# A change to a kernel

A Trainium2 kernel in raw Bass. Each change is traced through the code before it is run; then its result is given, and at the end why.

## The inputs

From the reference program:

~~~python
D_MODEL = 1024
BATCH = 1
SEQ = 1024
DEPTH = 1
DEC_BATCH = 1
DEC_SEQ = 64
PAST_LEN = 512
CHUNK = 64
D_MIX = D_MODEL
D_SSM = D_MIX // 2
D_CONV = D_MIX - D_SSM
SSM_GROUP = 16
N_SSM_GROUPS = D_SSM // SSM_GROUP
SSM_STATE = 64
CONV_WIDTH = 3
CONV_HEADS = 8
D_PROJ = D_SSM + 3 * D_CONV
N_EXPERTS = 64
TOP_K = 6
N_EXPERT_GROUPS = 8
TOPK_GROUPS = 4
D_EXPERT = 256
D_SHARED = D_EXPERT
ROUTED_SCALE = 2.5
MOE_BLOCK = 128
DEEPNORM_ALPHA = (2.0 * DEPTH) ** 0.25
DEEPNORM_BETA = (8.0 * DEPTH) ** -0.25
LN_EPS = 1e-5
RMS_EPS = 1e-6
kernel_name = 'hybrid_s5_shortconv_moe_stream'
~~~

The reference program's inputs, by name, type and shape:

~~~text
x_prompt: float32 [1, 1024, 1024]
x_sample: float32 [1, 64, 1024]
state_ssm_re: float32 [1, 1, 32, 64]
state_ssm_im: float32 [1, 1, 32, 64]
cache_conv: float32 [1, 1, 2, 512]
ln_in_g: float32 [1024]
ln_in_b: float32 [1024]
w_in: float32 [1, 1024, 2048]
lam_re: float32 [1, 32, 64]
lam_im: float32 [1, 32, 64]
log_dt: float32 [1, 32]
ssm_b_re: float32 [1, 32, 64, 16]
ssm_b_im: float32 [1, 32, 64, 16]
ssm_c_re: float32 [1, 32, 16, 64]
ssm_c_im: float32 [1, 32, 16, 64]
ssm_d: float32 [1, 512]
w_glu: float32 [1, 512, 512]
b_glu: float32 [1, 512]
conv_w: float32 [1, 3, 512]
beta_ssm: float32 [1, 512]
beta_conv: float32 [1, 512]
w_out: float32 [1, 1024, 1024]
ln1_g: float32 [1, 1024]
ln1_b: float32 [1, 1024]
w_router: float32 [1, 1024, 64]
router_bias: float32 [1, 64]
w_gate: float32 [1, 64, 1024, 256]
w_up: float32 [1, 64, 1024, 256]
w_down: float32 [1, 64, 256, 1024]
ws_gate: float32 [1, 1024, 256]
ws_up: float32 [1, 1024, 256]
ws_down: float32 [1, 256, 1024]
ln2_g: float32 [1, 1024]
ln2_b: float32 [1, 1024]
~~~

## The kernel

This version passes the check below. Parts that the changes do not touch are left out, as marked.

~~~python
from contextlib import ExitStack
import numpy as np
import concourse.bass as bass
from concourse import mybir
ALU = mybir.AluOpType
ACT = mybir.ActivationFunctionType
F32 = mybir.dt.float32
F32R = mybir.dt.float32r
I32 = mybir.dt.int32
BF16 = mybir.dt.bfloat16
P = 128
D = 1024
KD = D // P
N_PROMPT = 1024
N_SAMPLE = 64
N_TOK = N_PROMPT + N_SAMPLE
N_TILES = (N_TOK + P - 1) // P
LAST_ROWS = N_TOK - (N_TILES - 1) * P
ROWS = N_TILES * P
D_HALF = 512
KH = D_HALF // P
GROUPS = 32
GC = 16
STATE = 64
GT = P // GC
T = 8
NK = N_TOK // T
# ... lines 28 to 31 left out
TOP_K = 6
# ... lines 33 to 44 left out
CW = 384
TOK_CHUNKS = [(0, CW), (CW, CW), (2 * CW, N_TOK - 2 * CW)]
# ... lines 47 to 56 left out
U_WIDE = 3
# ... lines 58 to 67 left out
    def link(ins, sem=own):
        count[sem] = count.get(sem, 0) + 1
        ins.then_inc(sem, 1)
        eng.wait_ge(sem, count[sem])
# ... lines 72 to 82 left out
    def sb(self, name, shape, dt=F32, side=None):
        return self.ctx.enter_context(self.nc.sbuf_tensor(f"{self.stage}_{name}", shape, dt, side=side))
    def ps(self, name, shape, dt=F32):
        return self.ctx.enter_context(self.nc.psum_tensor(f"{self.stage}_{name}", shape, dt))
    def sem(self, name):
        self.sems.append(self.nc.alloc_semaphore(f"{self.stage}_{name}"))
        return self.sems[-1]
# ... lines 90 to 93 left out
def trunk_stage(nc, io, keep, co):
    with ExitStack() as ctx:
# ... lines 96 to 102 left out
        eps = m.sb("eps", [P, 1])
# ... lines 104 to 125 left out
        s_ln, s_par, s_b, s_c = m.sem("ln"), m.sem("par"), m.sem("b"), m.sem("c")
# ... lines 127 to 142 left out
        def _(sp):
# ... lines 144 to 153 left out
            for dst, src in ((lng, io.ln_in_g), (lnb, io.ln_in_b)):
                sp.dma_start(dst[:, :], src.partition_broadcast(P)).then_inc(s_ln, 16)
# ... lines 156 to 188 left out
        def _(act):
# ... lines 190 to 192 left out
            for k, (src, order) in enumerate((
                    (lr, (0, 1)), (li, (0, 1)), (h0, (0, 1)), (h0, (1, 0)))):
                slot = (0, 1, 3, 4)[k]
                for dst, s in dup(rows[:, slot, :], src, order):
                    act.dma_start(dst, s).then_inc(s_par, 16)
            with nc.allow_non_contiguous_dma(reason="a column of step sizes"):
                act.dma_start(ldt[:, :], io.log_dt.rearrange("a g -> g a")).then_inc(s_par, 16)
            def stats_of(i):
# ... lines 201 to 203 left out
                act.activation(neg[:, i:i + 1], sums[:, i:i + 1], ACT.Copy, scale=-1.0 / D).then_inc(s_neg, 1)
# ... lines 205 to 207 left out
            def std(i):
                act.wait_ge(s_square, i + 1)
                act.activation(rs[:, i:i + 1], squares[:, i:i + 1], ACT.Sqrt, bias=eps[:, 0:1],
                               scale=1.0 / D).then_inc(s_std, 1)
# ... lines 212 to 223 left out
            def u_out(n):
                ch, c = u_parts[n]
                lo, ln = TOK_CHUNKS[ch]
                act.wait_ge(s_u, n + 1)
                dst = ut[:, c % U_WIDE, :].rearrange("p (s k) -> p k s", s=T)
                if c >= U_WIDE and ch == 0:
                    act.wait_ge(co.s_uout[c - U_WIDE], 16)
                act.activation(dst[:, lo // T:(lo + ln) // T, :],
                               pu[:, n % 3, 0:ln].rearrange("p (k s) -> p k s", s=T), ACT.Copy).then_inc(s_uact, 1)
# ... lines 233 to 248 left out
            act.activation(co.decay[:, :], t[:, 1, :], ACT.Exp, scale=float(T)).then_inc(s_mag, 1)
# ... lines 250 to 306 left out
        def _(pe):
# ... lines 308 to 317 left out
            def u_part(n):
                ch, c = u_parts[n]
                lo, ln = TOK_CHUNKS[ch]
                pe.wait_ge(co.s_wl, c + 1)
                pe.wait_ge(s_low, min(6 * (ch + 1), 2 * N_TILES))
# ... lines 323 to 326 left out
                for j, (a, b) in enumerate(terms):
                    mm = pe.matmul(pu[:, n % 3, 0:ln], a, b, start=(j == 0), stop=(j == len(terms) - 1))
                mm.then_inc(s_u, 1)
# ... lines 330 to 355 left out
        def _(v):
            link = chain(v, s_v)
            tt, ts, stt = v.tensor_tensor, v.tensor_scalar, v.scalar_tensor_tensor
            def low(i):
                w = P if i < N_TILES - 1 else LAST_ROWS
                for half in range(2):
# ... lines 362 to 364 left out
                    tt(co.hT_l[at], pst[:, n % 3, :, 0:w], co.hT_h[at].bitcast(F32), ALU.subtract).then_inc(s_low, 1)
            def low_w(i):
                v.wait_ge(co.s_wh, i + 1)
                tt(co.win_l[:, i % SPLIT_RING, :, :], co.win[:, i % IN_RING, :, :],
                   co.win_h[:, i % SPLIT_RING, :, :].bitcast(F32), ALU.subtract).then_inc(co.s_wl, 1)
# ... lines 370 to 388 left out
            v.sem_inc(s_rows, 1)
# ... lines 390 to 477 left out
            v.sem_inc(s_bsw, 1)
# ... lines 479 to 488 left out
def mixing_stage(nc, io, keep, co):
    with ExitStack() as ctx:
# ... lines 491 to 516 left out
        sb = m.ps("ssm", [P, 4, 512])
        misc = m.ps("misc", [P, 512])
        s_small, s_const = m.sem("small"), m.sem("const")
# ... lines 520 to 542 left out
        def _(sp):
# ... lines 544 to 555 left out
            with nc.allow_non_contiguous_dma(reason="per-channel rows"):
                sp.dma_start(cacheT[:, :, 0], io.cache_conv[0, 0, 0].rearrange("(c p) -> p c", p=P)).then_inc(s_small, 16)
                sp.dma_start(cacheT[:, :, 1], io.cache_conv[0, 0, 1].rearrange("(c p) -> p c", p=P)).then_inc(s_small, 16)
                for k in range(3):
                    sp.dma_start(taps[:, :, k], io.conv_w[0, k].rearrange("(c p) -> p c", p=P)).then_inc(s_small, 16)
            sp.dma_start(dd[:, :, :], io.ssm_d[0].rearrange("(g c) -> g c", c=GC).partition_broadcast(GC)).then_inc(s_small, 16)
# ... lines 562 to 592 left out
            sp.wait_ge(s_cvout, 16 * 4 * KH)
            sp.wait_ge(s_yout, 16 * T * KH)
            sp.wait_ge(s_ycout, 16 * KH)
        @block.scalar
        def _(act):
# ... lines 598 to 603 left out
            for kind, c in order:
                if kind in column and IN_TILES.index((kind, c)) + 2 < len(IN_TILES):
                    high(IN_TILES.index((kind, c)) + 2)
                if kind in ("v", "gb"):
                    for (lo, ln) in TOK_CHUNKS:
# ... lines 609 to 611 left out
                        if kind == "v":
                            dst = v_sb[:, lo:lo + ln]
                            if c and lo == 0:
                                act.wait_ge(s_cv, c)
                        else:
                            dst = gb[:, lo:lo + ln]
                            if c and lo == 0:
                                act.wait_ge(s_ycout, 16 * c)
                        act.activation(dst, src, ACT.Copy).then_inc(s_pact, 1)
# ... lines 621 to 637 left out
        def _(pool):
# ... lines 639 to 648 left out
            pool.wait_ge(s_small, 16 * 6)
# ... lines 650 to 683 left out
        def _(pe):
            pn = 0
            for kind, c in order:
                if kind in column:
                    i = IN_TILES.index((kind, c))
                    pe.wait_ge(co.s_wl, i + 1)
                    for lo, ln in TOK_CHUNKS:
# ... lines 691 to 694 left out
                        for j, (a, b) in enumerate(terms):
                            mm = pe.matmul(proj[:, pn % 3, 0:ln], a, b, start=(j == 0), stop=(j == len(terms) - 1))
                        mm.then_inc(s_proj, 1)
# ... lines 698 to 706 left out
                if kind == "S":
                    pe.wait_ge(s_c, c + 1)
                    for h in range(2):
                        for q in range(4):
                            gi = 4 * h + q
                            mm = pe.matmul(sb[0:GC, 2 + h, q * P:(q + 1) * P], co.bb[:, GT * c + gi, :],
                                           c1[:, gi, 0:T * GC], start=True, stop=True)
                    mm.then_inc(s_k, 1)
                    pe.wait_ge(s_bt, 6 * (c + 1))
                    pe.wait_ge(s_uin, 16 * T * (c + 1))
                    for j, (g0, gn) in enumerate(TRIPLES):
# ... lines 718 to 725 left out
                        for q in range(gn):
                            mm = pe.matmul(sb[:, b, q * NK:(q + 1) * NK], btsw[:, g0 + q, :], u[:, g0 + q, :],
                                           start=True, stop=True)
                        mm.then_inc(s_bu, 1)
                if kind == "Y":
                    pe.wait_ge(s_toep, 16 * T * (c + 1))
                    pe.wait_ge(s_rot, c + 1)
                    for j, (g0, gn) in enumerate(TRIPLES):
                        for q in range(gn):
# ... lines 735 to 737 left out
                            mm = pe.matmul(o, c2[:, gi, :], hs[:, gi, :], start=False, stop=True)
                        mm.then_inc(s_y, 1)
            pe.wait_ge(s_fin, KH)
            for k in range(2):
                pe.matmul(misc[0:GROUPS, k * P:(k + 1) * P], fin[:, k, 0, :], keep.ident[:, :], start=True, stop=False)
                mm = pe.matmul(misc[0:GROUPS, k * P:(k + 1) * P], fin[:, k, 1, :], swap[:, :], start=False, stop=True)
            mm.then_inc(s_finp, 1)
        @block.vector
        def _(v):
            link = chain(v, s_v)
            tt, ts, stt = v.tensor_tensor, v.tensor_scalar, v.scalar_tensor_tensor
            v.wait_ge(s_small, 16 * 6)
# ... lines 750 to 842 left out
            def low_w(i):
                v.wait_ge(co.s_wh, i + 1)
                tt(co.win_l[:, i % SPLIT_RING, :, :], co.win[:, i % IN_RING, :, :],
                   co.win_h[:, i % SPLIT_RING, :, :].bitcast(F32), ALU.subtract).then_inc(co.s_wl, 1)
            low_w(U_FIRST + 1)
            for kind, c in order:
                if kind in column and IN_TILES.index((kind, c)) + 2 < len(IN_TILES):
                    low_w(IN_TILES.index((kind, c)) + 2)
# ... lines 851 to 861 left out
def output_stage(nc, io, keep, rt):
    with ExitStack() as ctx:
        m = Pools(nc, ctx, "out")
        w = Names()
        w.eps = m.sb("eps", [P, 2])
        w.rr = m.sb("rr", [P, N_TILES, 2])
        with ExitStack() as early:
            a = Pools(nc, early, "out")
            w.out_raw = a.sb("wo_raw", [P, KD, D], F32, "right")
        with ExitStack() as early:
            a = Pools(nc, early, "out")
            w.out_l, w.out_h = (a.sb(n, [P, KD, D], F32R, "right") for n in ("wo_l", "wo_h"))
        rt.raw_up = rt.pool.sb("raw_up", [P, UP_SLOTS, 2, KD, D_EXP], F32, "right")
        rt.raw_dn = rt.pool.sb("raw_dn", [P, DN_SLOTS, 2, D], F32, "right")
        project_stage(nc, io, keep, w, rt)
def project_stage(nc, io, keep, w, rt):
    with ExitStack() as ctx:
        m = Pools(nc, ctx, "proj")
        gT, ycT = keep.gT, keep.ycT
        lng, lnb = rt.raw_dn[:, 0, 0, :], rt.raw_dn[:, 0, 1, :]
        in_h, in_l = m.sb("in_h", [P, 2, KD, P], F32R), m.sb("in_l", [P, 2, KD, P], F32R)
        res = m.sb("res", [P, D])
        x, ax = rt.raw_dn[:, down_slot(0), :, :], rt.raw_dn[:, down_slot(1), :, :]
        w_rt = m.sb("w_rt", [P, KD, N_EXP])
# ... lines 886 to 889 left out
        NE, NG = N_EXP, N_EGRP
# ... lines 891 to 898 left out
        spare = keep.small[:, :]
# ... lines 900 to 902 left out
        bias, base = spare[:, (TOP_K + 4) * NE:(TOP_K + 5) * NE], m.sb("base", [P, NE])
# ... lines 904 to 913 left out
        dst = m.sb("dst", [P, N_TILES, TOP_K], I32)
        eo, jo, over, before = (m.sb(n, [P, 1]) for n in ("eo", "jo", "over", "before"))
        whole, uslot, odd, both, in0, in1 = (m.sb(n, [P, 1]) for n in ("whole", "uslot", "odd", "both", "in0", "in1"))
# ... lines 917 to 919 left out
        with ExitStack() as gate:
            ga = Pools(nc, gate, "glu")
            gn = ga.sb("gn", [P, KH, N_TOK])
# ... lines 923 to 929 stand in the diff
            ra = Pools(nc, raws, "raw")
# ... lines 931 to 948 stand in the diff
        s_tok, s_acc = [m.sem("tok0"), m.sem("tok1")], [m.sem("acc0"), m.sem("acc1")]
        s_inh, s_inl, s_po, s_z, s_zd, s_std, s_neg, s_x = (
            m.sem(n) for n in ("inh", "inl", "po", "z", "zd", "std", "neg", "x"))
# ... lines 952 to 954 left out
        s_bias, s_const = m.sem("bias"), m.sem("const")
        s_mask, s_rank, s_key, s_dst, s_count, s_put = (
            m.sem(n) for n in ("mask", "rank", "key", "dst", "count", "put"))
        s_hot, s_order, s_idx = m.sem("hot"), m.sem("order"), m.sem("idx")
        s_at, s_eo, s_t, s_lists, s_turned = (m.sem(n) for n in ("at", "eo", "t", "lists", "turned"))
# ... lines 960 to 966 stand in the diff
        def added(n):
            return (KH - 1) * (n // KH) + n % KH
        def chunk_of(q):
            return q * P // CW
        def rows_of(q):
            return LAST_ROWS if q == LAST else P
        def tile_of(q):
            return slice(q % N_TILES * P, q % N_TILES * P + rows_of(q))
        @block.sync
        def _(sp):
# ... lines 977 to 985 left out
            def prefetch(e):
                if e >= 2:
                    sp.wait_ge(rt.up_in[e % 2], 32 * (e // 2) + 32 * (e % 2))
                for side, src in enumerate((io.w_gate, io.w_up)):
                    sp.dma_start(rt.raw_up[:, e, side, :, :],
# ... lines 991 to 997 stand in the diff
                sp.dma_start(beta[:, KH:KD], io.beta_conv[0].rearrange("(c p) -> p c", p=P)).then_inc(s_small, 16)
            for k in range(KD):
                sp.dma_start(w.out_raw[:, k, :], io.w_out[0, k * P:(k + 1) * P, :]).then_inc(s_wo[k], 16)
                if k % 2:
                    c = k // 2
                    sp.dma_start(ycT[:, c, 0:N_TOK], io.yc[c * P:(c + 1) * P, :]).then_inc(s_yc[c], 16)
            sp.dma_start(res[:, :], io.resid[0:P, :]).then_inc(s_res, 16)
# ... lines 1005 to 1014 stand in the diff
            for k in range(2):
                sp.dma_start(dn_raw[:, k, :], io.ws_down[0, k * P:(k + 1) * P, :]).then_inc(s_wd, 16)
            for i in range(1, N_TILES):
# ... lines 1018 to 1020 left out
            sp.sem_inc(rt.up_in[1], 32)
            sp.sem_inc(rt.down_in[1], 16)
# ... lines 1023 to 1036 left out
        def _(act):
            def gelu(ch, c):
                lo, ln = TOK_CHUNKS[ch]
                steps = slice(lo // T, (lo + ln) // T)
                act.wait_ge(s_y[c], 16)
                act.activation(gn[:, c, lo:lo + ln].rearrange("p (k s) -> p s k", s=T),
                               gT[:, c, 0:N_TOK].rearrange("p (s k) -> p s k", s=T)[:, :, steps],
                               ACT.Gelu_apprx_tanh).then_inc(s_gelu, 1)
            def sigmoid(n):
                ch, mo = glu[n]
                lo, ln = TOK_CHUNKS[ch]
                act.wait_ge(s_glu, n + 1)
                if n >= 2:
                    act.wait_ge(s_mix, n - 1)
                act.activation(sig[:, n % 2, 0:ln], pl[:, n % 4, 0:ln], ACT.Sigmoid,
                               bias=bglu[:, mo:mo + 1]).then_inc(s_sig, 1)
            def square(n):
                ch, mo = glu[n]
                lo, ln = TOK_CHUNKS[ch]
                act.wait_ge(s_mix, n + 1)
                if n >= 3:
# ... lines 1058 to 1063 stand in the diff
                               scale=beta[:, k:k + 1]).then_inc(s_who, 1)
            def shared_high(j):
                raw, hi, _ = SHARED[j]
                if j < N_UP:
                    act.wait_ge(s_wi, 32)
# ... lines 1069 to 1078 stand in the diff
                    for c in range(KH):
                        act.wait_ge(s_yc[c], 16)
                if N_TILES + 2 > q >= 2:
                    act.wait_ge(s_po, 2 * (q - 1))
                elif q >= N_TILES + 2:
                    act.wait_ge(s_up, q - N_TILES - 1)
                if q >= N_TILES:
                    act.wait_ge(s_xt, 2 * (q - N_TILES + 1))
                n = rows_of(q)
                for part, src in enumerate((gT, ycT)):
# ... lines 1089 to 1096 stand in the diff
                                   ACT.Copy).then_inc(s_xt, 1)
            def normalise(i):
                act.wait_ge(s_zd, i + 1)
                act.activation(rs[:, 0:1], mv[:, 1:2], ACT.Sqrt, bias=w.eps[:, 1:2]).then_inc(s_std, 1)
                act.wait_ge(s_zd, i + 1)
                act.activation(rs[:, 1:2], mv[:, 0:1], ACT.Copy, scale=-1.0).then_inc(s_neg, 1)
# ... lines 1103 to 1133 left out
            act.wait_ge(s_ready, 1)
            for ch, c in passes:
                gelu(ch, c)
            act.wait_ge(s_small, 48)
            for n in range(len(glu)):
                sigmoid(n)
                if n:
                    square(n - 1)
                if n < KD:
# ... lines 1143 to 1153 stand in the diff
                if i >= 2:
                    gate(i - 2)
                in_high(i + 1)
# ... lines 1157 to 1163 stand in the diff
            turned(LAST - 1)
            normalise(LAST)
            silu(0)
# ... lines 1167 to 1185 left out
        def _(pool):
            link = chain(pool, s_pool)
            bound = pool.to_reg(SLOT_ROWS - 1)
            link(pool.memset(ssq[:, :, N_TOK:], 0.0))
            link(pool.memset(ones[:, :], 1.0))
# ... lines 1191 to 1205 stand in the diff
            link(pool.iota(dst[:, 0, :], pattern=[[0, TOP_K]], base=0, channel_multiplier=1))
            link(pool.tensor_copy(row[:, :], dst[:, 0, :]))
            link(pool.memset(sel[:, NE:], BIG))
# ... lines 1209 to 1217 left out
            def put(i):
                pool.wait_ge(s_dst, i + 1)
                for k in range(TOP_K):
# ... lines 1221 to 1229 stand in the diff
            pool.wait_ge(s_put, 16 * TOP_K * N_TILES)
            pool.indirect_dma_start(out=lists.rearrange("p s w -> p (s w)"), out_offset=None,
                                    in_=io.slots.rearrange("(r s) w -> r (s w)", s=P),
# ... lines 1233 to 1245 left out
        def _(pe):
            def split_product(out, a, b, free):
                (ah, al), (bh, bl) = a, b
                terms = [(s[:, k, :], t[:, k, free]) for k in range(ah.shape[1])
                         for s, t in ((ah, bh), (ah, bl), (al, bh))]
# ... lines 1251 to 1272 stand in the diff
            def project(i, h):
                n = 2 * i + h
                pe.wait_ge(s_inl, i + 1)
                if n == 0:
                    pe.wait_ge(s_wlo, KD)
                if n < 2:
                    pe.wait_ge(s_sig, len(glu) - 2 + 2 * n)
                if n >= 2:
                    pe.wait_ge(s_z, n - 1)
                for part in range(2):
                    ks = slice(KH * part, KH * (part + 1))
                    mm = split_product(po[:, n % 2, part, :], (in_h[:, i % 2, ks, :], in_l[:, i % 2, ks, :]),
                                       (w.out_h[:, ks, :], w.out_l[:, ks, :]), slice(512 * h, 512 * (h + 1)))
                mm.then_inc(s_po, 1)
            def turn_x(i):
                pe.wait_ge(s_x, i + 1)
                for h in range(2):
                    if i:
                        pe.wait_ge(s_xt, 2 * (i - 1) + h + 1)
                    for k in range(4):
                        tr = pe.transpose(pt[:, h, k * P:(k + 1) * P], x[:, i % 2, (4 * h + k) * P:(4 * h + k + 1) * P],
                                          keep.ident[:, :])
                    tr.then_inc(s_tr, 1)
            def route(i):
# ... lines 1297 to 1301 left out
                for k in range(KD):
                    src = (gT, ycT)[k // KH]
                    mm = pe.matmul(pm[:, 0:NE], src[:, k % KH, i * P:(i + 1) * P], w_rt[:, k, :], start=(k == 0),
                                   stop=(k == KD - 1))
                mm.then_inc(s_rl, 1)
# ... lines 1307 to 1313 stand in the diff
                mm = pe.matmul(pg[:, 0:NE], upper[:, :], mask_b[:, i, :], start=True, stop=(i == 0))
                for j in range(i):
                    mm = pe.matmul(pg[:, 0:NE], ones_b[:, :], mask_b[:, j, :], start=False, stop=(j == i - 1))
                mm.then_inc(s_rank, 1)
            def count():
                pe.wait_ge(s_mask, N_TILES)
                pe.wait_ge(s_xt, 2 * N_TILES)
                for j in range(N_TILES):
                    mm = pe.matmul(pt[:, 0, 0:NE], ones_b[:, :], mask_b[:, j, :], start=(j == 0),
                                   stop=(j == N_TILES - 1))
                mm.then_inc(s_count, 1)
            def up(j):
                q = N_TILES + j
                pe.wait_ge(s_inl, q + 1)
                if j == 0:
                    pe.wait_ge(s_wls, N_UP)
# ... lines 1330 to 1333 left out
                split_product(po[:, 0, j % 2, :], (in_h[:, q % 2, :, :], in_l[:, q % 2, :, :]), (w.in_h, w.in_l),
                              slice(0, 2 * D_EXP)).then_inc(s_up, 1)
            def turn_hid(j):
# ... lines 1337 to 1341 left out
                for k in range(2):
                    tr = pe.transpose(pm[:, 128 + k * P:128 + (k + 1) * P], hid[:, k * P:(k + 1) * P], keep.ident[:, :])
                tr.then_inc(s_ht, 1)
            def down(j):
# ... lines 1346 to 1348 left out
                else:
                    pe.wait_ge(s_z, 2 * N_TILES)
                    pe.wait_ge(s_wls, len(SHARED))
                for h in range(2):
                    mm = split_product(po[:, 1, h, :], (hid_h, hid_l), (w.dn_h, w.dn_l), slice(512 * h, 512 * (h + 1)))
                mm.then_inc(s_pd, 1)
# ... lines 1355 to 1358 left out
            def turn_tables():
                pe.wait_ge(s_eo, 1)
                for k, col in enumerate((in0, in1, uslot, dslot)):
                    tr = pe.transpose(pt[0:1, 0, k * P:(k + 1) * P], col[:, 0:1], keep.ident[:, :])
                tr.then_inc(s_t, 1)
            def turn_lists():
                pe.wait_ge(s_lists, 16)
# ... lines 1366 to 1383 stand in the diff
            rank(LAST - 6)
            route(LAST - 1)
            turn_hid(0)
# ... lines 1387 to 1407 left out
        def _(v):
            link = chain(v, s_v)
            tt, ts, stt = v.tensor_tensor, v.tensor_scalar, v.scalar_tensor_tensor
            def in_low(q):
                n = rows_of(q)
                for part, src in enumerate((gT, ycT)):
                    ks = slice(KH * part, KH * (part + 1))
                    v.wait_ge(s_inh, 2 * q + part + 1)
                    low = tt(in_l[:, q % 2, ks, 0:n], src[:, :, tile_of(q)], in_h[:, q % 2, ks, 0:n].bitcast(F32),
                             ALU.subtract)
                low.then_inc(s_inl, 1)
            def total(i, h):
                n = 2 * i + h
                cols = slice(512 * h, 512 * (h + 1))
# ... lines 1422 to 1429 left out
                link(stt(out=z, in0=po[:, n % 2, 0, :], scalar=w.rr[:, i, 0:1], in1=res[:, cols],
                         op0=ALU.mult, op1=ALU.add))
                link(stt(out=z, in0=po[:, n % 2, 1, :], scalar=w.rr[:, i, 1:2], in1=z, op0=ALU.mult, op1=ALU.add), s_z)
# ... lines 1433 to 1435 left out
            def norm(i):
                v.wait_ge(s_std, i + 1)
                v.wait_ge(s_neg, i + 1)
                link(v.reciprocal(rs[:, 0:1], rs[:, 0:1]))
# ... lines 1440 to 1445 left out
            def choose_groups(i):
# ... lines 1447 to 1450 left out
                link(tt(sel[:, 0:NE], sc[:, i % 2, :], bias, ALU.add))
# ... lines 1452 to 1462 left out
            def choose_experts(i):
# ... lines 1464 to 1469 left out
                v.sem_inc(s_mask, 1)
# ... lines 1471 to 1474 left out
                link(v.reciprocal(wsum[:, :], wsum[:, :]))
# ... lines 1476 to 1491 left out
            def hid_low(j):
                v.wait_ge(s_hh, j + 1)
                tt(hid_l[:, :, :], pm[:, 128:384].rearrange("p (k t) -> p k t", k=2), hid_h[:, :, :].bitcast(F32),
                   ALU.subtract).then_inc(s_hl, 1)
            def spread(kind, k):
# ... lines 1497 to 1499 left out
                link(v.reciprocal(many[:, k:k + 1], many[:, k:k + 1]))
                link(ts(same, same, 0.5, many[:, k:k + 1], ALU.subtract, ALU.mult))
                link(tt(kind, kind, same, ALU.mult))
            def diagonal(out, values):
                link(tt(cmp[0:NE, :], values[0:NE, :], keep.ident[0:NE, 0:NE], ALU.mult))
                link(v.reduce_sum(out[0:NE, :], cmp[0:NE, :], axis=mybir.AxisListType.X))
            def order_experts():
# ... lines 1507 to 1510 left out
                link(ts(nblk, nblk, ROUND, None, ALU.subtract))
# ... lines 1512 to 1530 left out
            def block_rows():
# ... lines 1532 to 1539 left out
                link(tt(jo[:, :], row[:, 0:1], before[:, :], ALU.subtract))
# ... lines 1541 to 1549 left out
            def block_counts():
                for slot, n in ((uslot, UP_SLOTS), (dslot, DN_SLOTS), (odd, 2)):
                    link(ts(whole[:, :], eo[:, :], 1.0 / n, 0.5 / n - 0.5, ALU.mult, ALU.add))
                    link(ts(whole[:, :], whole[:, :], ROUND, None, ALU.add))
                    link(ts(whole[:, :], whole[:, :], ROUND, None, ALU.subtract))
# ... lines 1555 to 1568 left out
            def mixed(n):
                ch, mo = glu[n]
                lo, ln = TOK_CHUNKS[ch]
                v.wait_ge(s_sig, n + 1)
                tt(gT[:, mo, lo:lo + ln], gn[:, mo, lo:lo + ln], sig[:, n % 2, 0:ln], ALU.mult).then_inc(s_mix, 1)
            def add_square(n):
                ch, mo = glu[n]
                lo, ln = TOK_CHUNKS[ch]
                v.wait_ge(s_sq, n + 1)
                if mo:
                    if n >= 2:
                        v.wait_ge(s_added, added(n - 1))
                    tt(ssq[:, 0, lo:lo + ln], ssq[:, 0, lo:lo + ln], sq[:, n % 2, 0:ln], ALU.add).then_inc(s_added, 1)
            def out_low(k):
# ... lines 1583 to 1590 stand in the diff
                    add_square(n - 1)
                if n < KD:
# ... lines 1593 to 1601 stand in the diff
                if i >= 3:
# ... lines 1603 to 1612 stand in the diff
            choose_experts(LAST - 2)
            in_low(LAST + 2)
            norm(LAST)
            hidden(0)
# ... lines 1617 to 1658 left out
def expert_stage(nc, io, keep, rt):
    with ExitStack() as ctx:
        m = Pools(nc, ctx, "moe")
        raw_up, raw_dn = rt.raw_up, rt.raw_dn
        up_h, up_l = m.sb("up_h", [P, 2, 2, KD, D_EXP], F32R), m.sb("up_l", [P, 2, 2, KD, D_EXP], F32R)
        idx_g, idx_s = m.sb("idx_g", [P, 2], I32), m.sb("idx_s", [P, 2], I32)
        xg = m.sb("xg", [P, 2, D])
        x_h, x_l = m.sb("x_h", [P, 2, KD, P], F32R), m.sb("x_l", [P, 2, KD, P], F32R)
# ... lines 1667 to 1672 left out
        eps, warm = m.sb("eps", [P, 1]), m.sb("warm", [P, 1])
# ... lines 1674 to 1689 left out
        s_lng, s_lnb, s_eps, s_sum, s_mean, s_square, s_neg, s_std, s_y, s_out, s_v = (
            m.sem(n) for n in ("lng", "lnb", "eps", "sum", "mean", "square", "neg", "std", "y", "out", "vch"))
# ... lines 1692 to 1697 left out
        total = [piece(t) for t in range(N_TILES)]
        lng, lnb = piece(12), piece(13)
        y_tail = [first_acc[N_TILES - 1], total[N_TILES - 1]]
# ... lines 1701 to 1731 left out
        def _(sp):
            def gate_up(e, slot, odd, until):
                expert = entry(sp, ORDER, e, N_EXP - 1)
                wait(sp, up_l_done, until)
                sp.sem_inc(sp_go, 1)
                wait(sp, up_in[odd], e * 16 + 16 * odd)
                sp.sem_inc(sp_go, 1)
# ... lines 1739 to 1741 left out
            def down(e, slot, odd, until):
                expert = entry(sp, ORDER, e, N_EXP - 1)
                wait(sp, dn_l_done, until)
                sp.sem_inc(sp_go, 1)
                wait(sp, down_in[odd], e * 8 + 8 * odd)
                sp.sem_inc(sp_go, 1)
# ... lines 1748 to 1773 left out
            sp.sem_inc(sp_go, 1)
# ... lines 1775 to 1777 left out
            sp.sem_inc(sp_go, 1)
# ... lines 1779 to 1784 left out
            sp.sem_inc(sp_go, 1)
            for i in range(N_TILES):
                sp.dma_start(total[i], io.acc[1][i * P:(i + 1) * P, :]).then_inc(s_x[i], 16)
                if EARLY <= i + EARLY - 1 < N_TILES:
                    load_first(i + EARLY - 1)
            for i in range(N_TILES):
                sp.wait_ge(s_y, i + 1)
                if i < N_TILES - 1:
                    sp.dma_start(io.out_y_p[0, i * P:(i + 1) * P, :], total[i]).then_inc(s_out, 16)
                else:
                    sp.dma_start(io.out_y_s[0], total[i][0:LAST_ROWS, :]).then_inc(s_out, 16)
            sp.wait_ge(s_out, 16 * N_TILES)
        @block.scalar
        def _(act):
# ... lines 1799 to 1806 left out
            def up_high_first(n, par, entries):
# ... lines 1808 to 1810 left out
                act.sem_inc(act_go, 1)
                wait(act, up_in[1], in1 * 2)
                act.sem_inc(act_go, 1)
# ... lines 1814 to 1838 left out
            def down_high(n, par, entries):
# ... lines 1840 to 1842 left out
                act.sem_inc(act_go, 1)
                wait(act, down_in[1], in1)
                act.sem_inc(act_go, 1)
                act.activation(dn_h[:, :, :], raw_dn[:, bass.ds(slot, 1), :, :].rearrange("p a k n -> p (a k) n"),
                               ACT.Copy).then_inc(dn_h_done, 1)
            def tail_high(n, k):
# ... lines 1849 to 1851 left out
                act.sem_inc(act_go, 1)
                wait(act, down_in[1], in1)
                act.sem_inc(act_go, 1)
# ... lines 1855 to 1896 left out
            act.sem_inc(act_go, 1)
            y_tail_out(second, 0, p_tr[:, :, :])
            y_tail_out(last, 1, p_dn[:, :, :])
            for i in range(N_TILES):
                act.wait_ge(s_sum, i + 1)
                act.activation(first_acc[i], total[i], ACT.Identity, accum_out=sums[:, i:i + 1]).then_inc(s_mean, 1)
                act.wait_ge(s_mean, i + 1)
                act.activation(neg[:, i:i + 1], sums[:, i:i + 1], ACT.Copy, scale=-1.0 / D).then_inc(s_neg, 1)
# ... lines 1905 to 1908 left out
                act.activation(rs[:, i:i + 1], squares[:, i:i + 1], ACT.Sqrt, bias=eps[:, 0:1],
                               scale=1.0 / D).then_inc(s_std, 1)
        @block.gpsimd
        def _(pool):
            bound = pool.to_reg(N_TOK - 1)
            def gather(n, par):
# ... lines 1915 to 1918 left out
                pool.sem_inc(go, 1)
# ... lines 1920 to 1922 left out
            def scatter(n, par):
# ... lines 1924 to 1926 left out
                pool.sem_inc(go, 1)
# ... lines 1928 to 1931 left out
            def scatter_tail(n, par, k, src):
                wait(pool, y_act, n + 1)
                pool.sem_inc(go, 1)
                wait(pool, added[par], dma_count(n - 2, par))
                pool.sem_inc(go, 1)
# ... lines 1937 to 1950 left out
            pool.memset(eps[:, :], LN_EPS).then_inc(s_eps, 1)
# ... lines 1952 to 1963 left out
        def _(pe):
            def up(n, par):
# ... lines 1966 to 1970 left out
                for i, (x, w) in enumerate(terms):
                    mm = pe.matmul(p_gu[:, par, :].rearrange("p (a n) -> p a n", a=2), x, w, start=(i == 0), stop=(i == len(terms) - 1))
                mm.then_inc(up_done, 1)
            def down(n, par):
# ... lines 1975 to 1977 left out
                for h in range(2):
# ... lines 1979 to 1981 left out
                    for i, (a, w) in enumerate(terms):
                        mm = pe.matmul(p_dn[:, h, :], a, w, start=(i == 0), stop=(i == len(terms) - 1))
                mm.then_inc(down_done, 1)
# ... lines 1985 to 2013 left out
            def down_tail(n, par, k, out):
                pe.wait_ge(tail_l_done, k + 1)
                wait(pe, hidl_done, n + 1)
                for h in range(2):
# ... lines 2018 to 2020 left out
                    for i, (a, w) in enumerate(terms):
                        mm = pe.matmul(out[:, h, :], a, w, start=(i == 0), stop=(i == len(terms) - 1))
                mm.then_inc(down_done, 1)
# ... lines 2024 to 2035 left out
        def _(v):
# ... lines 2037 to 2055 left out
            def hid_low(n, par):
                wait(v, hidh_done, n + 1)
                wait(v, down_done, n)
                tt(hid_l[:, :, :], p_ht[:, 0:2 * P].rearrange("p (k t) -> p k t", k=2),
                   hid_h[:, :, :].bitcast(F32), ALU.subtract).then_inc(hidl_done, 1)
            def hid_tail_low(n, k):
                wait(v, hidh_done, n + 1)
                tt(hid_split(x_l, k), p_ht[:, 0:2 * P].rearrange("p (k t) -> p k t", k=2),
                   hid_split(x_h, k).bitcast(F32), ALU.subtract).then_inc(hidl_done, 1)
            def down_low(n, par, slot):
                wait(v, dn_h_done, n + 1)
                tt(dn_l[:, :, :], raw_dn[:, bass.ds(slot, 1), :, :].rearrange("p a k n -> p (a k) n"),
                   dn_h[:, :, :].bitcast(F32), ALU.subtract).then_inc(dn_l_done, 1)
# ... lines 2069 to 2084 left out
            def tail_low(n, k):
                slot = entry(v, DOWN, n, DN_SLOTS - 1)
                v.wait_ge(tail_h_done, k + 1)
                tt(tail_split(up_l, k), raw_dn[:, bass.ds(slot, 1), :, :].rearrange("p a k n -> p (a k) n"),
                   tail_split(up_h, k).bitcast(F32), ALU.subtract).then_inc(tail_l_done, 1)
# ... lines 2090 to 2109 left out
            for i in range(N_TILES + 2):
                if i < N_TILES:
                    v.wait_ge(s_x[i], 32)
                    tt(total[i], total[i], first_acc[i], ALU.add).then_inc(s_sum, 1)
                if i >= 2:
                    affine(i - 2)
def build(nc, args):
    io = Names()
    io.x_prompt, io.x_sample, io.state_ssm_re = args["x_prompt"], args["x_sample"], args["state_ssm_re"]
    io.state_ssm_im, io.cache_conv, io.ln_in_g = args["state_ssm_im"], args["cache_conv"], args["ln_in_g"]
    io.ln_in_b, io.w_in, io.lam_re = args["ln_in_b"], args["w_in"], args["lam_re"]
    io.lam_im, io.log_dt, io.ssm_b_re = args["lam_im"], args["log_dt"], args["ssm_b_re"]
    io.ssm_b_im, io.ssm_c_re, io.ssm_c_im = args["ssm_b_im"], args["ssm_c_re"], args["ssm_c_im"]
    io.ssm_d, io.w_glu, io.b_glu = args["ssm_d"], args["w_glu"], args["b_glu"]
    io.conv_w, io.beta_ssm, io.beta_conv = args["conv_w"], args["beta_ssm"], args["beta_conv"]
    io.w_out, io.ln1_g, io.ln1_b = args["w_out"], args["ln1_g"], args["ln1_b"]
    io.w_router, io.router_bias, io.w_gate = args["w_router"], args["router_bias"], args["w_gate"]
    io.w_up, io.w_down, io.ws_gate = args["w_up"], args["w_down"], args["ws_gate"]
    io.ws_up, io.ws_down, io.ln2_g = args["ws_up"], args["ws_down"], args["ln2_g"]
    io.ln2_b, io.out_y_p, io.out_y_s = args["ln2_b"], args["out_y_p"], args["out_y_s"]
    io.out_ssm_re_p, io.out_ssm_im_p, io.out_conv_p = args["out_ssm_re_p"], args["out_ssm_im_p"], args["out_conv_p"]
    io.out_ssm_re_s, io.out_ssm_im_s, io.out_conv_s = args["out_ssm_re_s"], args["out_ssm_im_s"], args["out_conv_s"]
    def dram(name, shape):
        return nc.dram_tensor(name, shape, F32, kind="Internal").ap()
    io.resid = dram("resid", (ROWS, D))
    io.ud = dram("ud", (D_HALF, N_TOK))
    io.yd = dram("yd", (D_HALF, N_TOK))
    io.yc = dram("yc", (D_HALF, N_TOK))
    io.slots = dram("slots", (SLOT_ROWS, 2))
    io.tok = dram("tok", (ROWS, D))
    io.acc = [dram("acc0", (ROWS, D)), dram("acc1", (ROWS, D))]
    with ExitStack() as ctx:
        m = Pools(nc, ctx, "keep")
        keep = Names()
        keep.ident = m.sb("ident", [P, P])
        keep.small = m.sb("small", [P, 8 * P])
        with ExitStack() as moe:
# ... lines 2147 to 2155 left out
            with ExitStack() as first:
# ... lines 2157 to 2177 left out
                co.s_uout = [f.sem(f"uout{c}") for c in range(KH)]
# ... lines 2179 to 2206 left out
        args[name] = nc.dram_tensor(f"{name}_dram", shape, _mybir.dt.from_np(_np.dtype("float32")),
                                    kind="ExternalOutput").ap()
# ... lines 2209 to 2211 left out
~~~

## The check

Each version is built for the chip and then run in the instruction-level simulator with its race detector on. The run must end, and the outputs must be finite and agree with the reference within bounds. A version can fail by a data race, a semaphore race, a deadlock, NaN or inf, wrong values, a read of memory that it has not written, or a refusal by the build. The simulator fills memory that was never written with NaN and refuses most reads of bytes that still belong to an earlier tile.

## Change 1, to the kernel above

~~~diff
--- before.py
+++ after.py
@@ -923,7 +923,7 @@
             w_glu = ga.sb("w_glu", [P, KH, D_HALF])
             bglu = ga.sb("bglu", [P, KH])
             beta = ga.sb("beta", [P, KD])
-            sig, sq = ga.sb("sig", [P, 2, CW]), ga.sb("sq", [P, 2, CW])
+            sig, sq, sqy = (ga.sb(n, [P, 2, CW]) for n in ("sig", "sq", "sqy"))
             ssq = ga.sb("ssq", [P, 2, ROWS])
             ones = ga.sb("ones", [P, 1])
         with ExitStack() as raws:
@@ -931,18 +931,18 @@
             in_raw, dn_raw = ra.sb("wi", [P, KD, 2 * D_EXP]), ra.sb("wd", [P, 2, D])
         w.in_l, w.dn_l = m.sb("wi_l", [P, KD, 2 * D_EXP], F32R), m.sb("wd_l", [P, 2, D], F32R)
         w.in_h, w.dn_h = m.sb("wi_h", [P, KD, 2 * D_EXP], F32R), m.sb("wd_h", [P, 2, D], F32R)
-        sqt = keep.small[:, 0:CW]
         po = m.ps("po", [P, 2, 2, 512])
         pt = m.ps("pt", [P, 2, 512])
         pg = m.ps("pg", [P, 512])
         pm = m.ps("pm", [P, 512])
         pl = po[:, :, :, :].rearrange("p a b n -> p (a b) n")
-        s_wg, s_small, s_ready = m.sem("wg"), m.sem("small"), m.sem("ready")
+        s_wg = [m.sem(f"wg{k}") for k in range(KH)]
+        s_small, s_ready = m.sem("small"), m.sem("ready")
         s_y, s_yc = [m.sem(f"y{c}") for c in range(KH)], [m.sem(f"yc{c}") for c in range(KH)]
         s_wo = [m.sem(f"wo{k}") for k in range(KD)]
         s_wi, s_wd = m.sem("wi"), m.sem("wd")
         s_gelu, s_glu, s_sig, s_mix, s_sq, s_added = (m.sem(n) for n in ("gelu", "glu", "sig", "mix", "sq", "added"))
-        s_ysq, s_ss, s_rt = m.sem("ysq"), m.sem("ss"), m.sem("rt")
+        s_ysq, s_yadd, s_ss, s_rt = m.sem("ysq"), m.sem("yadd"), m.sem("ss"), m.sem("rt")
         s_who, s_wlo, s_whs, s_wls = (m.sem(n) for n in ("who", "wlo", "whs", "wls"))
         s_ln, s_v, s_pool = m.sem("ln"), m.sem("vch"), m.sem("poolch")
         s_res, s_alpha, s_ax = (m.sem(n) for n in ("res", "alpha", "ax"))
@@ -960,7 +960,11 @@
         block = ctx.enter_context(nc.Block())
         LAST = N_TILES - 1
         glu = [(ch, mo) for ch in range(len(TOK_CHUNKS)) for mo in range(KH)]
-        passes = [(ch, c) for c in range(KH) for ch in (0, 1)] + [(2, c) for c in range(KH)]
+        N_CH = len(TOK_CHUNKS)
+        passes = [(ch, c) for c in range(KH) for ch in range(N_CH)]
+        y_parts = [(c, lo, ln) for c in range(KH) for lo, ln in TOK_CHUNKS]
+        SUMS = 3
+        groups = [slice(N_TILES // SUMS * g, N_TILES // SUMS * (g + 1)) for g in range(SUMS)]
         SHARED = [tuple(t[:, 2 * k:2 * k + 2, :] for t in (in_raw, w.in_h, w.in_l)) for k in range(KD // 2)]
         SHARED += [tuple(t[:, k, :] for t in (dn_raw, w.dn_h, w.dn_l)) for k in range(2)]
         N_UP = KD // 2
@@ -991,7 +995,7 @@
                                  src[0, e].rearrange("(p k) n -> p k n", p=P)).then_inc(rt.up_in[e % 2], 16)
             for c in range(KH):
                 sp.dma_start(gT[:, c, 0:N_TOK], io.yd[c * P:(c + 1) * P, :]).then_inc(s_y[c], 16)
-            sp.dma_start(w_glu[:, :, :], io.w_glu[0].rearrange("(k p) n -> p k n", p=P)).then_inc(s_wg, 16)
+                sp.dma_start(w_glu[:, c, :], io.w_glu[0, c * P:(c + 1) * P, :]).then_inc(s_wg[c], 16)
             with nc.allow_non_contiguous_dma(reason="per-channel rows"):
                 sp.dma_start(bglu[:, :], io.b_glu[0].rearrange("(c p) -> p c", p=P)).then_inc(s_small, 16)
                 sp.dma_start(beta[:, 0:KH], io.beta_ssm[0].rearrange("(c p) -> p c", p=P)).then_inc(s_small, 16)
@@ -1005,10 +1009,9 @@
             sp.dma_start(lng[:, :], io.ln1_g[0].partition_broadcast(P)).then_inc(s_ln, 16)
             sp.dma_start(lnb[:, :], io.ln1_b[0].partition_broadcast(P)).then_inc(s_ln, 16)
             sp.dma_start(w_rt[:, :, :], io.w_router[0].rearrange("(k p) n -> p k n", p=P)).then_inc(s_wr, 16)
-            sp.wait_ge(s_ysq, 1)
             sp.dma_start(bias, io.router_bias[0].partition_broadcast(P)).then_inc(s_bias, 16)
             sp.wait_ge(s_wlo, KD)
-            sp.wait_ge(s_ss, 1)
+            sp.wait_ge(s_ss, SUMS)
             for half, src in enumerate((io.ws_gate, io.ws_up)):
                 sp.dma_start(in_raw[:, :, D_EXP * half:D_EXP * (half + 1)],
                              src[0].rearrange("(k p) n -> p k n", p=P)).then_inc(s_wi, 16)
@@ -1058,6 +1061,13 @@
                     act.wait_ge(s_added, added(n - 2))
                 dst = ssq[:, 0, lo:lo + ln] if mo == 0 else sq[:, n % 2, 0:ln]
                 act.activation(dst, gT[:, mo, lo:lo + ln], ACT.Square).then_inc(s_sq, 1)
+            def square_y(n):
+                c, lo, ln = y_parts[n]
+                act.wait_ge(s_yc[c], 16)
+                if n >= N_CH + 2:
+                    act.wait_ge(s_yadd, n - N_CH - 1)
+                dst = sqy[:, n % 2, 0:ln] if c else ssq[:, 1, lo:lo + ln]
+                act.activation(dst, ycT[:, c, lo:lo + ln], ACT.Square).then_inc(s_ysq, 1)
             def out_high(k):
                 act.wait_ge(s_wo[k], 16)
                 act.activation(w.out_h[:, k, :], w.out_raw[:, k, :], ACT.Copy,
@@ -1069,10 +1079,10 @@
                 else:
                     act.wait_ge(s_wd, 32)
                 act.activation(hi, raw, ACT.Copy).then_inc(s_whs, 1)
-            def row_scales():
-                act.wait_ge(s_ss, 1)
-                act.activation(w.rr[:, :, :].rearrange("p a b -> p (a b)"), pg[:, 0:2 * N_TILES], ACT.Sqrt,
-                               bias=w.eps[:, 0:1], scale=1.0 / D_HALF).then_inc(s_rt, 1)
+            def row_scales(g):
+                act.wait_ge(s_ss, g + 1)
+                act.activation(w.rr[:, groups[g], :], pg[:, 0:2 * N_TILES].rearrange("p (a b) -> p a b", b=2)[:, groups[g], :],
+                               ACT.Sqrt, bias=w.eps[:, 0:1], scale=1.0 / D_HALF).then_inc(s_rt, 1)
             def in_high(q):
                 if q < N_TILES:
                     act.wait_ge(s_mix, KH * (chunk_of(q) + 1))
@@ -1089,8 +1099,6 @@
                     act.activation(in_h[:, q % 2, KH * part:KH * (part + 1), 0:n], src[:, :, tile_of(q)],
                                    ACT.Copy).then_inc(s_inh, 1)
             def turned(i):
-                if i == 0:
-                    act.wait_ge(s_ysq, 1)
                 for h, dst_t in enumerate((gT, ycT)):
                     act.wait_ge(s_tr, 2 * i + h + 1)
                     act.activation(dst_t[:, :, i * P:(i + 1) * P], pt[:, h, :].rearrange("p (k t) -> p k t", k=4),
@@ -1143,11 +1151,18 @@
                     out_high(n)
                 if n == KD:
                     in_high(0)
+                if n >= KD:
+                    square_y(2 * n - len(glu))
+                    square_y(2 * n - len(glu) + 1)
+                elif n >= KH:
+                    square_y(n - KH)
             square(len(glu) - 1)
             residual(0)
             for i in range(N_TILES):
                 if i >= 2:
                     turned(i - 2)
+                if 1 <= i < SUMS:
+                    row_scales(i)
                 if i:
                     normalise(i - 1)
                     residual(i)
@@ -1157,7 +1172,7 @@
                 if i:
                     scaled(i - 1)
                 else:
-                    row_scales()
+                    row_scales(0)
                 if 2 <= i < 2 + len(SHARED):
                     shared_high(i - 2)
             in_high(LAST + 2)
@@ -1191,15 +1206,6 @@
             link(pool.memset(w.eps[:, 0:1], RMS_EPS))
             link(pool.memset(w.eps[:, 1:2], LN_EPS))
             pool.sem_inc(s_ready, 1)
-            for c in range(KH):
-                pool.wait_ge(s_yc[c], 16)
-                for lo, ln in TOK_CHUNKS:
-                    total = ssq[:, 1, lo:lo + ln]
-                    y = ycT[:, c, lo:lo + ln]
-                    link(pool.tensor_tensor(sqt[:, 0:ln] if c else total, y, y, ALU.mult))
-                    if c:
-                        link(pool.tensor_tensor(total, total, sqt[:, 0:ln], ALU.add))
-            pool.sem_inc(s_ysq, 1)
             link(pool.memset(ones_b[:, :], 1.0))
             link(pool.affine_select(out=upper[:, :], in_=ones_b[:, :], compare_op=ALU.is_gt, fill=0.0, base=0,
                                     pattern=[[1, P]], channel_multiplier=-1))
@@ -1221,9 +1227,6 @@
                     pool.indirect_dma_start(out=io.slots, in_=pay[:, i, k, :], in_offset=None,
                                             out_offset=bass.IndirectOffsetOnAxis(ap=dst[:, i, k:k + 1], axis=0),
                                             bounds_check=bound, oob_is_err=False).then_inc(s_put, 16)
-            for j, (raw, hi, lo) in enumerate(SHARED):
-                pool.wait_ge(s_whs, j + 1)
-                pool.tensor_tensor(lo, raw, hi.bitcast(F32), ALU.subtract).then_inc(s_wls, 1)
             for i in range(N_TILES):
                 put(i)
             pool.wait_ge(s_at, 1)
@@ -1251,22 +1254,33 @@
                 for i, (s, t) in enumerate(terms):
                     mm = pe.matmul(out, s, t, start=(i == 0), stop=(i == len(terms) - 1))
                 return mm
+            def gate_products_first():
+                lo, ln = TOK_CHUNKS[0]
+                for k in range(KH):
+                    pe.wait_ge(s_wg[k], 16)
+                    pe.wait_ge(s_gelu, passes.index((0, k)) + 1)
+                    for mo in range(KH):
+                        mm = pe.matmul(pl[:, mo, 0:ln], w_glu[:, k, mo * P:(mo + 1) * P], gn[:, k, lo:lo + ln],
+                                       start=(k == 0), stop=(k == KH - 1))
+                        if k == KH - 1:
+                            mm.then_inc(s_glu, 1)
             def gate_product(n):
                 ch, mo = glu[n]
                 lo, ln = TOK_CHUNKS[ch]
-                if n >= 4:
-                    pe.wait_ge(s_sig, n - 3)
+                pe.wait_ge(s_sig, n - 3)
                 for k in range(KH):
                     if mo == 0:
                         pe.wait_ge(s_gelu, passes.index((ch, k)) + 1)
                     mm = pe.matmul(pl[:, n % 4, 0:ln], w_glu[:, k, mo * P:(mo + 1) * P], gn[:, k, lo:lo + ln],
                                    start=(k == 0), stop=(k == KH - 1))
                 mm.then_inc(s_glu, 1)
-            def square_sums():
-                pe.wait_ge(s_ysq, 1)
+            def square_sums(g):
+                pe.wait_ge(s_yadd, len(y_parts) - N_CH)
                 pe.wait_ge(s_added, added(len(glu) - 1))
+                if g:
+                    pe.wait_ge(s_rt, g)
                 for part in range(2):
-                    for i in range(N_TILES):
+                    for i in range(N_TILES)[groups[g]]:
                         mm = pe.matmul(pg[:, 2 * i + part:2 * i + part + 1], ssq[:, part, i * P:(i + 1) * P], ones[:, :],
                                        start=True, stop=True)
                 mm.then_inc(s_ss, 1)
@@ -1307,7 +1321,7 @@
             def rank(i):
                 if i == 0:
                     pe.wait_ge(s_const, 1)
-                    pe.wait_ge(s_rt, 1)
+                    pe.wait_ge(s_rt, SUMS)
                 else:
                     pe.wait_ge(s_key, i)
                 pe.wait_ge(s_mask, i + 1)
@@ -1366,18 +1380,22 @@
                 for k in range(2):
                     tr = pe.transpose(pt[:, 1, k * P:(k + 1) * P], lists[:, :, k], keep.ident[:, :])
                 tr.then_inc(s_turned, 1)
-            pe.wait_ge(s_wg, 16)
-            for n in range(len(glu)):
+            gate_products_first()
+            for n in range(KH, len(glu)):
                 gate_product(n)
             for i in range(N_TILES):
                 project(i, 0)
                 if i == 0:
-                    square_sums()
+                    square_sums(0)
+                if i == 1:
+                    square_sums(2)
                 if i >= 2:
                     route(i - 2)
                 if i >= 7:
                     rank(i - 7)
                 project(i, 1)
+                if i == 0:
+                    square_sums(1)
                 if i:
                     turn_x(i - 1)
             up(0)
@@ -1583,8 +1601,21 @@
                 v.wait_ge(s_who, k + 1)
                 stt(out=w.out_l[:, k, :], in0=w.out_raw[:, k, :], scalar=beta[:, k:k + 1],
                     in1=w.out_h[:, k, :].bitcast(F32), op0=ALU.mult, op1=ALU.subtract).then_inc(s_wlo, 1)
+            def add_square_y(n):
+                c, lo, ln = y_parts[n]
+                v.wait_ge(s_ysq, n + 1)
+                if c:
+                    if n >= 2 * N_CH:
+                        v.wait_ge(s_yadd, n - 2 * N_CH + 1)
+                    tt(ssq[:, 1, lo:lo + ln], ssq[:, 1, lo:lo + ln], sqy[:, n % 2, 0:ln], ALU.add).then_inc(s_yadd, 1)
+            def shared_low(j):
+                raw, hi, lo = SHARED[j]
+                v.wait_ge(s_whs, j + 1)
+                tt(lo, raw, hi.bitcast(F32), ALU.subtract).then_inc(s_wls, 1)
+            def scale_rows(g):
+                v.wait_ge(s_rt, g + 1)
+                link(v.reciprocal(w.rr[:, groups[g], :], w.rr[:, groups[g], :]))
             v.wait_ge(s_ready, 1)
-            v.wait_ge(s_gelu, len(passes))
             for n in range(len(glu)):
                 mixed(n)
                 if n:
@@ -1593,9 +1624,13 @@
                     out_low(n)
                 if n == KD:
                     in_low(0)
+                if n >= KD:
+                    add_square_y(2 * n - len(glu))
+                    add_square_y(2 * n - len(glu) + 1)
+                elif n >= KH:
+                    add_square_y(n - KH)
             add_square(len(glu) - 1)
-            v.wait_ge(s_rt, 1)
-            link(v.reciprocal(w.rr[:, :, :], w.rr[:, :, :]))
+            scale_rows(0)
             for i in range(N_TILES):
                 if i:
                     total(i - 1, 1)
@@ -1603,10 +1638,14 @@
                     choose_experts(i - 3)
                 if i:
                     norm(i - 1)
+                if 1 <= i < SUMS:
+                    scale_rows(i)
                 total(i, 0)
                 in_low(i + 1)
                 if i >= 2:
                     choose_groups(i - 2)
+                if 3 <= i < 3 + len(SHARED):
+                    shared_low(i - 3)
                 if i >= 7:
                     place(i - 7)
             total(LAST, 1)
~~~

### Trace

1. Hunks in order.
- Allocation: `sqy` [P,2,384] joins the `gate` pool, between `sq` and `ssq`.
- `sqt` (columns 0:384 of `keep.small`) goes; `s_wg` becomes four semaphores; `s_yadd` is new.
- `passes` becomes c-major over three chunks; `y_parts` (12), `SUMS`=3 and `groups` (0:3, 3:6, 6:9) are new.
- sync: `w_glu` is loaded per c; the `s_ysq` wait before `bias` goes; `s_ss` is awaited at 3.
- scalar: `square_y`, `row_scales(g)`; `turned(0)` loses its `s_ysq` wait.
- gpsimd: the squares of `ycT` and the shared-weight low parts go.
- tensor: `gate_products_first`, `square_sums(g)`, and `rank(0)` waits `s_rt` 3.
- vector: `add_square_y`, `shared_low`, `scale_rows`; the `s_gelu` wait goes.

2. Layout. Does `sqy` push anything out or under live data? Gate bytes per partition: gn 17408, w_glu 8192, bglu 16, beta 32, sig 3072, sq 3072, sqy 3072, ssq 9216, ones 4: 44084. The same base then holds in_raw+dn_raw (24576), which in_l+dn_l cover exactly, followed by in_h+dn_h up to 49152. The high-water mark is still 49152, so space does not grow.
`sqy` and `ssq` now lie under in_h and dn_h. Those are written by `shared_high`, after `s_wi` or `s_wd` at 32. Both loads follow `sp.wait_ge(s_wlo, KD)` and `sp.wait_ge(s_ss, SUMS)`. `s_ss`=3 follows the PE waits on `s_yadd` 9 and `s_added` 9, so every reader of sqy, sq, ssq and ones has finished. gn, w_glu, sig and bglu are covered through `s_glu`, `s_sig`, `s_mix`, `s_sq` and `s_added`; beta through `s_wlo`. Closed.

3. Gate products. `passes.index((0,k))+1` is 1, 4, 7, 10. For each k, four matmuls go to `pl[:, mo, 0:384]`, mo 0..3, each in its own 2 KiB bank. Four open groups with `start=(k == 0)` therefore do not clear each other's bits. At k=3, `s_glu` rises 1..4 in the order mo=0..3, which `sigmoid(n)` expects. `gate_product(4)` waits `s_sig` 1 (bank 0 has been read) and gelu counts 2, 5, 8, 11; `gate_product(8)` waits counts 3, 6, 9, 12. Each `w_glu[:, c, :]` receives rows c*P..c*P+127, the same layout as before, and is awaited by `s_wg[k]`.

4. The removed `v.wait_ge(s_gelu, len(passes))`. Can `mixed` overwrite gT that a gelu still reads? Gelu reads strided columns across the whole row of gT, so `mixed(n)`, writing gT[:, mo, lo:lo+ln], must follow all three gelus of row mo. For mo=0..2 these are passes up to 9, and `s_glu`≥1 already follows `s_gelu`≥10 on PE. For mo=3, passes 10 and 11 (0-based) remain. `mixed(3)` waits `s_sig`≥4, raised by `sigmoid(3)`, queued on ScalarE behind all twelve gelus. The Trainium skill's PSUM page states that the ScalarE queue is strict FIFO and that engine-attached increments fire on completion. The gelus' reads thus precede that increment. This is the thinnest ordering in the change, but it closes.

5. `square_y` and `add_square_y`. Scalar calls: n=4..7 give parts 0..3; n=8 gives 4, 5; n=11 gives 10, 11. All 12 are covered, and vector uses the same schedule. Parts 0..2 write ssq[:,1,chunk]; parts 3..11 alternate sqy slots. Add n raises `s_yadd` to n-2. `square_y(5)` waits `s_yadd` 1, the add of part 3 in the same slot; `square_y(11)` waits 7, the add of part 9. `add_square_y(6)` waits `s_yadd` 1, the add of part 3 on the same chunk; part 11 waits 6, the add of part 8. Parts 3..5 follow parts 0..2 through `s_ysq`. The final count is 9, equal to `len(y_parts) - N_CH`.
Source bytes: `s_yc[c]` is awaited. The columns N_TOK: of ssq come from the pool memset before `s_ready`, which both scalar and vector await.

6. Can scalar and vector stall each other here? Scalar at n=8 needs `s_yadd` 1, added by vector at n=7, which needs only scalar work through n=7. Scalar at n=9 needs 2 and 3, added by vector at n=8 after `in_low(0)`, whose `in_high(0)` precedes on scalar at n=8. At n=11, `square_y(11)` needs 7, added by vector at n=10. No cycle.

7. Row sums and bank pg. `square_sums(0)` follows `project(0, 0)`; `square_sums(1)` follows `project(0, 1)` and waits `s_rt` 1; `square_sums(2)` follows `project(1, 0)` and waits `s_rt` 2. So PE never writes pg while scalar reads an earlier group, and scalar waits `s_ss` g+1 before reading. `rank(0)` waits `s_rt` 3. `start=True` clears bits, not data, and every column is a single-matmul result. Input and output of `row_scales(g)` are both [P,3,2]; the groups' rr bytes are disjoint. `scale_rows(g)` waits `s_rt` g+1 and is linked before `total(i, 0)` for i=g; group 1 is first used by tile 3 and is scaled at i=1.

8. Does the sync queue create a loop? The residual loads for i≥1 come after the `s_ss` 3 wait, so tile 1's `res` needs `square_sums(2)`. That needs `project(1, 0)`: `s_z` 1 from `total(0, 0)` (tile 0's res is already loaded) and `in_low(1)`, vector i=0, fed by `in_high(1)` on scalar i=0. It also needs `s_rt` 2: `row_scales(1)` sits before `normalise(0)` and `residual(1)` on scalar at i=1, and its `s_ss` 2 needs only `s_rt` 1. No step of that chain needs tile 1's residual.
`row_scales(2)` at i=2 follows `turned(0)`, which needs `turn_x(0)`. PE reaches it after `project(1, 1)`, whose `s_z` 2 is `total(0, 1)`, first on vector at i=1. No cycle in the printed lines.

9. Removed waits. `turned(0)` overwrites ycT; its `s_tr` comes from PE after `square_sums`, hence after `s_yadd` 9, which implies `s_ysq` 12. The squares have finished reading. The `bias` load goes to columns 640:704 of `keep.small`, disjoint from old `sqt`; its former wait protected no printed access to those columns. Other uses of `keep.small` are left out. gpsimd's constants run earlier; the printed ones touch no gate buffer by name.

10. `shared_low(j)`, j=0..5 at i=3..8, waits `s_whs` j+1 from scalar at i=2..7. The lo tile covers raw exactly, so it is an equal-pattern in-place subtraction, and all operands are in SBUF with 4-byte types. `up(0)` waits 4 and `down` 6 on `s_wls`; both come. `shared_high(0)` waits `s_wi` 32, whose loads need `s_ss` 3, reached while PE is at i=1. Closed.

11. Weighing: every new count resolves, bank pg alternates under `s_rt` and `s_ss`, and the memory reuse is covered by `s_ss` 3. The riskiest access is `mixed(3)` writing gT row 3, closed by `v.wait_ge(s_sig, n + 1)` with ScalarE's FIFO order. A pass is expected; the residual risk lies in that ordering and in left-out lines.

Verdict before the run: it passes the check (chance of passing: 82 in 100).

### Result

The version passed the check. It also gave the right result on a Trainium2 chip.

## Why change 1 passed

A near version failed with a data race:

~~~text
PsumBankConflict: PSUM bank conflict (core 0): PE WRITE(proj_pg) and the earlier Activation READ(proj_pg) both use PSUM bank 6, partitions 0-31, and nothing orders them: the earlier instruction is Activation instruction #219 and engine PE is only synchronized with Activation instructions through #215.
Prior Instruction I-3602 : ACT Activation wait:S[proj_ss]>=1 out=[dt.float32@out_rr_set:[[18, 128], [1, 6]]] in=[dt.float32@proj_pg_set:[[512, 128], [1, 6]], dt.float32@out_eps_set:[[2, 128], [1, 1]], 0.001953125, 0] func=ActivationFunctionType.Sqrt  update:S[proj_rt]++1
[cut]
~~~

From that version to this one:

~~~diff
--- before.py
+++ after.py
@@ -1278,4 +1278,6 @@
                 pe.wait_ge(s_yadd, len(y_parts) - N_CH)
                 pe.wait_ge(s_added, added(len(glu) - 1))
+                if g:
+                    pe.wait_ge(s_rt, g)
                 for part in range(2):
                     for i in range(N_TILES)[groups[g]]:
~~~

The place where the near version broke is PSUM tile `pg`. The single pass of row sums is now split into three groups that share its one bank: `square_sums(g)` on PE writes columns 6g to 6g+5, while `row_scales(g)` on ScalarE reads group g's six columns. The groups use different columns but the same bank and partitions. The PSUM skill page states that a TensorE write and a ScalarE read of one bank and quadrant at once collide even at disjoint columns, so ordering is needed by bank, not by address.

`if g:` with `pe.wait_ge(s_rt, g)` supplies it. `square_sums(1)` starts after the Sqrt of group 0 has raised `s_rt` to 1, and `square_sums(2)` after it reaches 2. In the other direction, `act.wait_ge(s_ss, g + 1)` holds each read until its sums are written.

The near version lacks exactly those two lines. Its message names a PE write of `proj_pg` against ACT's I-3602, the Sqrt waiting on `S[proj_ss]>=1` and reading `[1, 6]`: six columns, group 0. PE was synchronized with Activation only through #215, and the read is #219. The write is therefore likely that of `square_sums(1)`, issued after `project(0, 1)`; the part of the message shown does not print the PE instruction.

The trace in hindsight. Step 7 decided it: it put the three PE writes and the ScalarE reads in one bank and closed them with `s_rt` 1 and 2, the very lines whose absence raised the conflict. Step 11 names `mixed(3)` as riskiest, and the near run shows only the `pg` hazard. Recounted and agreeing: 44084 and 49152 bytes, gelu counts 1, 4, 7, 10 and 2, 5, 8, 11, nine `s_yadd` increments, six shared parts. Step 9 on `keep.small` and the earlier gpsimd work, and step 8 on the residual loads, rest partly on left-out lines; the pass settles them for the simulator, and the correct chip run adds only that this one run was right.

To carry over. When one PSUM pass is split into groups that another engine reads between writes, check that each later write waits for the earlier group's read to complete, even where the columns are disjoint, because the collision rule goes by bank and quadrant.
